# Earlier weight loads for the first feed-forward input projection, with staging tiles in the `act` pool shared with the half-sum buffers

A Trainium2 kernel in Tile, reviewed for correctness before it was run.

## The reference

~~~python
import jax, jax.numpy as jnp
from jax import lax
import numpy as np
D_MODEL = 1024
BATCH = 1
SEQ = 512
DEPTH = 2
HEAD_DIM = 64
MIX_WIDTH = D_MODEL
ATT_Q_HEADS = (MIX_WIDTH // 2) // HEAD_DIM
ATT_KV_HEADS = 2
ATT_GROUP = ATT_Q_HEADS // ATT_KV_HEADS
ATT_WIDTH = ATT_Q_HEADS * HEAD_DIM
ATT_KV_WIDTH = ATT_KV_HEADS * HEAD_DIM
WINDOW = 128
BLOCK = 128
RWKV_HEADS = (MIX_WIDTH // 4) // HEAD_DIM
RWKV_WIDTH = RWKV_HEADS * HEAD_DIM
DECAY_LORA = 64
ICLR_LORA = 64
GATE_LORA = 128
RWKV_GN_EPS = 64e-5
CONV_WIDTH = MIX_WIDTH - ATT_WIDTH - RWKV_WIDTH
CONV_K = 3
ATT_PROJ_WIDTH = ATT_WIDTH + 2 * ATT_KV_WIDTH
RWKV_SIZES = (RWKV_WIDTH, RWKV_WIDTH, RWKV_WIDTH, DECAY_LORA, ICLR_LORA, GATE_LORA)
RWKV_PROJ_WIDTH = 3 * RWKV_WIDTH + DECAY_LORA + ICLR_LORA + GATE_LORA
CONV_PROJ_WIDTH = 3 * CONV_WIDTH
PROJ_WIDTH = ATT_PROJ_WIDTH + RWKV_PROJ_WIDTH + CONV_PROJ_WIDTH
D_FF = 2816
N_MOD = 9
EPS = 1e-6
kernel_name = "hymba_style_hybrid_swa_rwkv7_shortconv_macaron_adaln"
def rms_norm(x, gain):
    xf = x.astype(jnp.float32)
    y = xf * lax.rsqrt(jnp.mean(xf * xf, axis=-1, keepdims=True) + EPS)
    return (y * gain.astype(jnp.float32)).astype(x.dtype)
def swiglu(x, w_in, w_out):
    gate, up = jnp.split(x @ w_in, 2, axis=-1)
    return (jax.nn.silu(gate) * up) @ w_out
def token_shift(p):
    return jnp.pad(p, ((0, 0), (1, 0), (0, 0)))[:, :-1]
def sliding_window_sink_attention(qkv, q_gain, k_gain, sinks):
    B, T, _ = qkv.shape
    nb = T // BLOCK
    q, k, v = jnp.split(qkv, [ATT_WIDTH, ATT_WIDTH + ATT_KV_WIDTH], axis=-1)
    q = rms_norm(q.reshape(B, T, ATT_Q_HEADS, HEAD_DIM), q_gain)
    k = rms_norm(k.reshape(B, T, ATT_KV_HEADS, HEAD_DIM), k_gain)
    v = v.reshape(B, T, ATT_KV_HEADS, HEAD_DIM)
    qb = q.reshape(B, nb, BLOCK, ATT_KV_HEADS, ATT_GROUP, HEAD_DIM)
    def band(z):
        zb = z.reshape(B, nb, BLOCK, ATT_KV_HEADS, HEAD_DIM)
        prev = jnp.pad(zb, ((0, 0), (1, 0), (0, 0), (0, 0), (0, 0)))[:, :-1]
        return jnp.concatenate([prev, zb], axis=2)
    kb, vb = band(k), band(v)
    scores = jnp.einsum('bnqhgd,bnkhd->bnhgqk', qb, kb).astype(jnp.float32) * (HEAD_DIM ** -0.5)
    blk = jnp.arange(nb)[:, None, None] * BLOCK
    q_pos = blk + jnp.arange(BLOCK)[None, :, None]
    k_pos = blk - BLOCK + jnp.arange(2 * BLOCK)[None, None, :]
    diff = q_pos - k_pos
    mask = (k_pos >= 0) & (diff >= 0) & (diff < WINDOW)
    scores = jnp.where(mask[None, :, None, None], scores, -jnp.inf)
    sink = sinks.astype(jnp.float32).reshape(ATT_KV_HEADS, ATT_GROUP)[None, None, :, :, None, None]
    sink = jnp.broadcast_to(sink, scores.shape[:-1] + (1,))
    probs = jax.nn.softmax(jnp.concatenate([scores, sink], axis=-1), axis=-1)[..., :-1]
    out = jnp.einsum('bnhgqk,bnkhd->bnqhgd', probs.astype(v.dtype), vb)
    return out.reshape(B, T, ATT_WIDTH)
def rwkv7_time_mix(p, mu, w0, w_w2, a0, w_a2, w_g2, k_k, k_a, r_k, gn_w, gn_b):
    B, T, _ = p.shape
    f32 = jnp.float32
    p = p + mu * (token_shift(p) - p)
    r, k, v, wd, ad, gd = jnp.split(p, np.cumsum(RWKV_SIZES)[:-1].tolist(), axis=-1)
    r, k, v = r.astype(f32), k.astype(f32), v.astype(f32)
    w_log = -jax.nn.softplus(-(w0 + jnp.tanh(wd) @ w_w2).astype(f32)) - 0.5
    decay = jnp.exp(-jnp.exp(w_log))
    a = jax.nn.sigmoid((a0 + ad @ w_a2).astype(f32))
    g = (jax.nn.sigmoid(gd) @ w_g2).astype(f32)
    kk = (k * k_k).reshape(B, T, RWKV_HEADS, HEAD_DIM)
    kk = kk / jnp.maximum(jnp.linalg.norm(kk, axis=-1, keepdims=True), 1e-12)
    k = k * (1.0 + (a - 1.0) * k_a)
    hs = lambda z: z.reshape(B, T, RWKV_HEADS, HEAD_DIM)
    r, k, v, a, decay = hs(r), hs(k), hs(v), hs(a), hs(decay)
    def step(S, inp):
        r_t, w_t, k_t, v_t, kk_t, a_t = inp
        s_kk = jnp.einsum('bhvk,bhk->bhv', S, kk_t)
        S = (S * w_t[:, :, None, :] - s_kk[..., None] * (kk_t * a_t)[:, :, None, :]
             + v_t[..., None] * k_t[:, :, None, :])
        return S, jnp.einsum('bhvk,bhk->bhv', S, r_t)
    xs = tuple(jnp.swapaxes(z, 0, 1) for z in (r, decay, k, v, kk, a))
    S0 = jnp.zeros((B, RWKV_HEADS, HEAD_DIM, HEAD_DIM), f32)
    _, y = lax.scan(step, S0, xs)
    y = jnp.swapaxes(y, 0, 1)
    mean = jnp.mean(y, axis=-1, keepdims=True)
    var = jnp.mean(jnp.square(y - mean), axis=-1, keepdims=True)
    y = ((y - mean) * lax.rsqrt(var + RWKV_GN_EPS)).reshape(B, T, RWKV_WIDTH) * gn_w + gn_b
    bonus = jnp.sum(r * k * r_k, axis=-1, keepdims=True) * v
    y = (y + bonus.reshape(B, T, RWKV_WIDTH)) * g
    return y.astype(p.dtype)
def short_conv_mix(p, conv_w):
    b_gate, c_gate, h = jnp.split(p, [CONV_WIDTH, 2 * CONV_WIDTH], axis=-1)
    u = c_gate * h
    y = lax.conv_general_dilated(u, conv_w[:, None, :].astype(u.dtype), window_strides=(1,),
                                 padding=[(CONV_K - 1, 0)], dimension_numbers=('NWC', 'WIO', 'NWC'),
                                 feature_group_count=CONV_WIDTH)
    return b_gate * y
def setup_inputs(seed: int = 0) -> dict:
    key = jax.random.key(seed)
    ks = iter(jax.random.split(key, 32))
    nrm = lambda shape, s: jax.random.normal(next(ks), shape, jnp.float32) * s
    L, D = DEPTH, D_MODEL
    return {
        'x': nrm((BATCH, SEQ, D), 1.0),
        'c': nrm((BATCH, D), 1.0),
        'w_ada': nrm((L, D, N_MOD * D), 0.1 * D ** -0.5),
        'b_ada': nrm((L, N_MOD * D), 0.01),
        'g_ffn1': 1.0 + nrm((L, D), 0.05),
        'w_ffn1_in': nrm((L, D, 2 * D_FF), D ** -0.5),
        'w_ffn1_out': nrm((L, D_FF, D), D_FF ** -0.5),
        'g_mix': 1.0 + nrm((L, D), 0.05),
        'w_mix_in': nrm((L, D, PROJ_WIDTH), D ** -0.5),
        'w_mix_out': nrm((L, MIX_WIDTH, D), MIX_WIDTH ** -0.5),
        'att_q_gain': 1.0 + nrm((L, HEAD_DIM), 0.05),
        'att_k_gain': 1.0 + nrm((L, HEAD_DIM), 0.05),
        'att_sinks': nrm((L, ATT_Q_HEADS), 1.0),
        'rwkv_mu': jax.random.uniform(next(ks), (L, RWKV_PROJ_WIDTH), jnp.float32),
        'rwkv_w0': jax.random.uniform(next(ks), (L, RWKV_WIDTH), jnp.float32, -6.0, -1.0),
        'rwkv_w_w2': nrm((L, DECAY_LORA, RWKV_WIDTH), 0.1 * DECAY_LORA ** -0.5),
        'rwkv_a0': nrm((L, RWKV_WIDTH), 0.1),
        'rwkv_a_w2': nrm((L, ICLR_LORA, RWKV_WIDTH), 0.1 * ICLR_LORA ** -0.5),
        'rwkv_g_w2': nrm((L, GATE_LORA, RWKV_WIDTH), GATE_LORA ** -0.5),
        'rwkv_k_k': 1.0 + nrm((L, RWKV_WIDTH), 0.1),
        'rwkv_k_a': 1.0 + nrm((L, RWKV_WIDTH), 0.1),
        'rwkv_r_k': nrm((L, RWKV_HEADS, HEAD_DIM), 0.1),
        'rwkv_gn_w': 1.0 + nrm((L, RWKV_WIDTH), 0.05),
        'rwkv_gn_b': nrm((L, RWKV_WIDTH), 0.01),
        'conv_w': nrm((L, CONV_K, CONV_WIDTH), CONV_K ** -0.5),
        'g_ffn2': 1.0 + nrm((L, D), 0.05),
        'w_ffn2_in': nrm((L, D, 2 * D_FF), D ** -0.5),
        'w_ffn2_out': nrm((L, D_FF, D), D_FF ** -0.5),
    }
def reference(x, c, w_ada, b_ada, g_ffn1, w_ffn1_in, w_ffn1_out, g_mix, w_mix_in, w_mix_out,
              att_q_gain, att_k_gain, att_sinks, rwkv_mu, rwkv_w0, rwkv_w_w2, rwkv_a0, rwkv_a_w2,
              rwkv_g_w2, rwkv_k_k, rwkv_k_a, rwkv_r_k, rwkv_gn_w, rwkv_gn_b, conv_w,
              g_ffn2, w_ffn2_in, w_ffn2_out):
    h = x
    B = x.shape[0]
    c_act = jax.nn.silu(c)
    for l in range(DEPTH):
        mod = (c_act @ w_ada[l] + b_ada[l]).reshape(B, N_MOD, D_MODEL)
        sh1, sc1, gt1, sh2, sc2, gt2, sh3, sc3, gt3 = [mod[:, i, None, :] for i in range(N_MOD)]
        hn = rms_norm(h, g_ffn1[l]) * (1.0 + sc1) + sh1
        h = h + 0.5 * (1.0 + gt1) * swiglu(hn, w_ffn1_in[l], w_ffn1_out[l])
        hn = rms_norm(h, g_mix[l]) * (1.0 + sc2) + sh2
        proj = hn @ w_mix_in[l]
        p_att, p_rwkv, p_conv = jnp.split(proj, [ATT_PROJ_WIDTH, ATT_PROJ_WIDTH + RWKV_PROJ_WIDTH], axis=-1)
        y_att = sliding_window_sink_attention(p_att, att_q_gain[l], att_k_gain[l], att_sinks[l])
        y_rwkv = rwkv7_time_mix(p_rwkv, rwkv_mu[l], rwkv_w0[l], rwkv_w_w2[l], rwkv_a0[l], rwkv_a_w2[l],
                                rwkv_g_w2[l], rwkv_k_k[l], rwkv_k_a[l], rwkv_r_k[l], rwkv_gn_w[l], rwkv_gn_b[l])
        y_conv = short_conv_mix(p_conv, conv_w[l])
        mixed = jnp.concatenate([y_att, y_rwkv, y_conv], axis=-1) @ w_mix_out[l]
        h = h + (1.0 + gt2) * mixed
        hn = rms_norm(h, g_ffn2[l]) * (1.0 + sc3) + sh3
        h = h + 0.5 * (1.0 + gt3) * swiglu(hn, w_ffn2_in[l], w_ffn2_out[l])
    return h
_drawn_inputs = setup_inputs
def setup_inputs(seed=0):
    import zlib
    import numpy as np
    out = dict(_drawn_inputs(seed))
    spreads = {}
    factors = {'att_q_gain': 6.777,
     'att_k_gain': 7.327,
     'att_sinks': 12.419,
     'rwkv_w_w2': 8.0,
     'rwkv_a0': 3.526,
     'rwkv_a_w2': 3.645,
     'rwkv_gn_w': 3.338,
     'rwkv_gn_b': 8.0}
    for name, (base, spread) in spreads.items():
        noise = np.random.default_rng([zlib.crc32(name.encode()), seed]).standard_normal(out[name].shape)
        drawn = base * np.exp(spread * noise) if base else spread * noise
        out[name] = __import__('jax').numpy.asarray(drawn.astype(out[name].dtype))
    for name, factor in factors.items():
        out[name] = (out[name] * factor).astype(out[name].dtype)
    return out
~~~

## The kernel before

This version passed the check below.

Parts that the change does not touch are left out, as marked.

~~~python
import math
from contextlib import nullcontext
import concourse.bass as bass
import concourse.tile as tile
from concourse import mybir
from concourse._compat import with_exitstack
F32 = mybir.dt.float32
F32R = mybir.dt.float32r
I32 = mybir.dt.int32
AF = mybir.ActivationFunctionType
ALU = mybir.AluOpType
AXL = mybir.AxisListType
ORDER = mybir.DependencyInfo(mybir.DependencyClass.NoSync, mybir.DependencyReason.DATA)
SYNC = mybir.DependencyInfo(mybir.DependencyClass.Sync, mybir.DependencyReason.DATA)
P = 128
D = 1024
T = 512
L = 2
KD = D // P
FF = 2816
NF = FF // P
EPS = 1e-6
GN_EPS = 64e-5
NB = T // P
CH = 64
NC = T // CH
HB = math.exp(-0.5) / 2
BASE = 16
PAD = 24
PLAN = """
# ... lines 31 to 38 left out
HALF = {"a": slice(0, KD // 2), "b": slice(KD // 2, KD)}
BANK = ("r0", "r0", "mm", "r1", "r1", "mm")
GROUPS = ((0, 12), (12, 22))
STEP = 0.65
PACE = {"rwkv": 1.1, "att": 1.0, "LT": 1.0}
LOG = False
# ... lines 45 to 50 left out
PAR, NPAR = _columns((
# ... lines 52 to 55 left out
CON, NCON = _columns((
# ... lines 57 to 60 left out
def trunk_kernel(ctx, tc, ins, out, layers=L, phases=("ffn1", "mix", "ffn2")):
    nc = tc.nc
    PSUM = bass.MemoryType.PSUM
    const = ctx.enter_context(tc.tile_pool(name="const", bufs=1))
    small_ = ctx.enter_context(tc.tile_pool(name="small", bufs=2))
    hp_ = ctx.enter_context(tc.tile_pool(name="hres", bufs=1))
    wp = ctx.enter_context(tc.tile_pool(name="wp", bufs=3))
    hnp = [ctx.enter_context(tc.tile_pool(name=n, bufs=KD)) for n in ("hnp", "hnp2")]
    sp = ctx.enter_context(tc.tile_pool(name="sp", bufs=2))
    ps = ctx.enter_context(tc.tile_pool(name="ps", bufs=4, space=PSUM))
    dram = ctx.enter_context(tc.tile_pool(name="dram", bufs=1, space=bass.MemoryType.DRAM))
    tt, stt, ts = nc.vector.tensor_tensor, nc.vector.scalar_tensor_tensor, nc.vector.tensor_scalar
    act, mm = nc.scalar.activation, nc.tensor.matmul
    def E(name="e", dt=F32):
        return sp.tile([P, T], dt, name=name, tag="e", bufs=4)
    BANKS = ("mm", "r0", "r1", "x")
    turn = [0]
    def psum(shape, name, tag="x"):
        return ps.tile(shape, F32, name=name, tag=tag, bufs=2)
    def psmm(tags=("mm",)):
        turn[0] += 1
        return psum([P, T], "ps_mm", tags[turn[0] % len(tags)])
    def weave(x):
        return x.rearrange("p (b a) -> p a b", b=2)
# ... lines 85 to 97 left out
    def mm3(acc, w, k, x, sl, start, stop):
        wH, wL, xH, xL = w[0][:, k], w[1][:, k], weave(x[0][:, sl]), weave(x[1][:, sl])
        acc = paired(acc)
        mm(acc, wH, xH, start=start, stop=False)
        mm(acc, wH, xL, start=False, stop=False)
        latest["large"] = mm(acc, wL, xH, start=False, stop=stop)
    latest = {}
    def queue_behind(name):
        return tc.issue_after(latest[name].ins) if name in latest else nullcontext()
    def split(hi, lo, src, behind=None):
        a, d = behind or (None, None)
        with queue_behind(a):
            nc.scalar.copy(hi, src)
        with queue_behind(d):
            return nc.vector.tensor_sub(lo, src, hi.bitcast(F32))
    ALL = slice(0, T)
    HALVES = (slice(0, T // 2), slice(T // 2, T))
    rows = (slice(0, CH), slice(CH, P))
    cT = const.tile([P, KD], F32, name="cT")
    nc.sync.dma_start(cT, ins["cT"])
    con = const.tile([P, NCON], F32, name="con")
    nc.sync.dma_start(con[:, :P], ins["con"][:, :P])
    h = []
    for i in range(0, KD, 2):
        t = hp_.tile([P, 2, T], F32, name=f"h{i}")
        nc.sync.dma_start(t, ins["xT"][i // 2])
        h += [t[:, 0], t[:, 1]]
    par = const.tile([P, L, NPAR], F32, name="par")
    nc.sync.dma_start(par, ins["par"])
    const.tile([P, PAD], F32, name="pad")
    cact = const.tile([P, KD], F32, name="cact")
    act(cact, cT, AF.Silu)
    ones_f = sp.tile([P, P], F32, name="ones_f", tag="e", bufs=4)
    nc.vector.memset(ones_f, 1.0)
    ones_r = const.tile([P, P], F32R, name="ones_r")
# ... lines 133 to 136 left out
    for name, v in (("eps", EPS), ("eps64", 64 * EPS), ("gneps", GN_EPS), ("nhb", -HB)):
        t = const.tile([P, 1], F32, name=f"v_{name}")
# ... lines 139 to 157 left out
    silu_c = dram.tile([P, D], F32, name="silu_c", tag="silu_c")
    def ada_crep(pool):
        c = pool.tile([P, D], F32, name="crep", tag="crep", bufs=1)
        nc.sync.dma_start(c, silu_c)
        return c
    def ada_load(w):
        nc.gpsimd.dma_start(w, ins["wadaT"][todo[0]])
        return w, todo.pop(0)
    def ada_sums(cols, crep, behind=None):
        with tc.issue_after(behind.ins) if behind else nullcontext():
            for m, (w, (l, i, k)) in enumerate(cols):
                if (l, i) not in mod:
                    mod[l, i] = const.tile([P, KD], F32, name=f"mod{l}_{i}")
                ada_dot(mod[l, i][:, k : k + 1], w, crep)
                k0 = k if m == 0 or k == 0 else k0
                if k == KD - 1 or m == len(cols) - 1:
                    v = mod[l, i][:, k0 : k + 1]
                    tt(v, v, prm(l, "b_ada")[:, i * KD + k0 : i * KD + k + 1], ALU.add)
    def ada_steps(pool, crep, n, behind=None):
        cols = []
        for _ in todo[:n]:
            ada_turn[0] += 1
            cols.append(ada_load(pool.tile([P, D], F32, name="wada", tag=("first", "third", "sum1")[ada_turn[0] % 3], bufs=1)))
        ada_sums(cols, crep, behind)
    def ada_until(pool, crep, l, i):
        while todo and todo[0] <= (l, i, KD - 1):
            ada_steps(pool, crep, 1)
    def new_ss():
        return sp.tile([P, T], F32, name="ss", tag="ss")
    def add_ss(ss, i, sl=ALL):
        if ss is None:
            return
        if i == 0:
# ... lines 191 to 198 left out
    def norm(l, g, ish, isc, ss):
        hn = [tuple(hnp[k // 4].tile([P, T], F32R, name=n, tag="hn") for n in ("hnH", "hnL")) for k in range(KD)]
        gm = small_.tile([P, KD], F32, name="gmod", tag="gmod")
# ... lines 202 to 204 left out
        def stats(sl, sqs):
            pt = psum([P, 2], "ps_ss")
            for b in range(2):
                cols = slice(b * P, (b + 1) * P)
                parts = [ss[:, sl][:, cols]] + [sq[:, cols] for sq in sqs]
                for n, x in enumerate(parts):
                    mm(pt[:, b : b + 1], x, ones[:, :1], start=n == 0, stop=n == len(parts) - 1)
            r = E("rstd")[:, :2]
            latest["act"] = act(r, pt, AF.Sqrt, bias=vals["eps"], scale=1.0 / D)
            latest["dve"] = nc.vector.reciprocal(r, r)
            rstd[sl.start] = r
        def spread(sl):
            r, pt = rstd[sl.start], psum([P, T // 2], "ps_rstd", "r0" if sl.start else "x")
            for b in range(2):
                mm(pt[:, b * P : (b + 1) * P], r[:, b : b + 1].to_broadcast([P, P]), cst("ident"), start=True, stop=True, is_transpose=True)
            rstd[sl.start] = pt
        def apply(sl, ks=range(KD)):
            for i in ks:
                a, b, sh = hn[i][0][:, sl], hn[i][1][:, sl], mod[l, ish][:, i : i + 1]
                t = E("hn_t")[:, : T // 2]
                stt(t, h[i][:, sl], gm[:, i : i + 1], rstd[sl.start], ALU.mult, ALU.mult)
                latest["act"] = latest["norm_act"] = act(a, t, AF.Identity, bias=sh)
                latest["dve"] = latest["norm_dve"] = stt(b, t, sh, a.bitcast(F32), ALU.add, ALU.subtract)
        return hn, scale, stats, spread, apply
    loads = []
    def load_w(src, n=KD, raw=None, pair=None, behind=None):
        w = raw or wp.tile([P, KD, P], F32, name="wraw", tag="wraw", bufs=2)
        wH, wL = pair or (wp.tile([P, KD, P], F32R, name=x, tag=x, bufs=4) for x in ("wH", "wL"))
        loads.append(nc.sync.dma_start(w[:, :n], src))
        latest["w"] = split(wH[:, :n], wL[:, :n], w[:, :n], behind)
        return wH, wL
    def projector(srcs, hn, tags, pts=None, ahead=0, ready=(), first=("mm", "mm", "r1")):
        ws = list(ready)
        def fetch(n):
            places = {3: ("norm_act", "norm_dve"), 4: ("act", "dve")} if ready else {}
            ws.extend(load_w(s, behind=places.get(len(ws))) for s in srcs[len(ws) : n])
        if pts is None:
            fetch(3)
            pts = [psum([P, T], "ps_mm", tag) for tag in first]
            for sl in HALVES:
                for k in range(KD):
                    for w, pt in zip(ws, pts):
                        mm3(pt[:, sl], w, k, hn[k], sl, k == 0 and sl is HALVES[0], k == KD - 1 and sl is HALVES[1])
                    yield
            whole = [Woven(pt, 2) for pt in pts]
        else:
            ws.extend(None for _ in pts)
            whole = [Woven(pt) for pt in pts]
        n0 = len(pts)
        fetch(n0 + ahead)
        yield from whole
        for n in range(n0, len(srcs)):
            fetch(n + 1 + ahead)
            w = ws[n]
            pt = psmm(tags)
            for k in range(KD):
                mm3(pt, w, k, hn[k], ALL, k == 0, k == KD - 1)
                yield
            yield Woven(pt)
    def residual(pt, i, gate, ss, sl=ALL):
        hs = inorder(h[i][:, sl])
        done = stt(hs, Woven(pt).view, gate[:, i : i + 1], hs, ALU.mult, ALU.add)
        add_ss(ss, i, sl)
        return done
    def last_residual(pt, i, gate, ss, sl):
        residual(pt, i, gate, None, sl)
        return None if ss is None else square(i, sl)
    def ffn(l, w_in, w_pair, w_out, hn, im, ss, need, then, first, ready, coming):
        H2 = T // 2
        lo_, hi_ = HALVES
        with tc.tile_pool(name="act", bufs=1) as ap_:
            com = {n: tuple(ap_.tile([P, 4, H2], F32R, name=x, tag="com", bufs=8) for x in ("comH", "comL")) for n in ("P1", "P2", "T3", "T4")}
            n_first = 2 if first is None else 4
            tiles = (t for t in projector([w_in[l, j, g] for j in range(2 * n_first) for g in range(2)], hn, BANKS[:3], first, 1, ready) if t is not None)
            xs, waiting, done, after, second = {}, [], [None], [None], [None]
            def flush():
                for f in waiting:
                    done[0] = f()
                waiting.clear()
            def hl(w, add_to=None):
                pair = tuple(wp.tile([P, KD, P], F32R, name=x, tag=x, bufs=4) for x in ("wH", "wL"))
                parted = split(*pair, w)
                if add_to is not None:
                    with tc.issue_after(parted.ins):
                        tt(add_to, add_to, w, ALU.add)
                return pair
            def raw(src, tag=None):
                w = (ap_.tile if tag else wp.tile)([P, KD, P], F32, name=tag or "wraw", tag=tag or "wraw", bufs=1 if tag else 2)
                with tc.issue_after(after[0].ins) if after[0] else nullcontext():
                    nc.sync.dma_start(w, src)
                return w
            def plus(w, src):
                nc.gpsimd.dma_start(w, src, accum_op=ALU.add)
            def new_x(p):
                X = tuple(ap_.tile([P, 2, T], F32R, name=x, tag="act", bufs=12) for x in ("actH", "actL"))
                for i in range(2):
                    xs[2 * p + i] = tuple(x[:, i] for x in X)
                return X
            rows_, sums = [], {}
            def whole(n):
                for k in (2 * n, 2 * n + 4):
                    x = ap_.tile([P, 2, T], F32, name="x", tag="act", bufs=12)
                    for i in range(2):
                        tt(x[:, i], *(t.bitcast(F32) for t in hn[k + i]), ALU.add)
                    rows_.append(x)
            def combine(name):
                tags = {"P1": "crep", "P2": "sum1", "T3": "crep"}
                if n_first == 4:
                    tags.update(P1="first", T3="first")
                q = sums["P2"] if name == "T4" else ap_.tile([P, 4, H2], F32, name="q", tag=tags[name], bufs=1)
                sums[name] = q
                for n in range(2):
                    x1, x2, y = rows_[2 * n], rows_[2 * n + 1], q[:, 2 * n : 2 * n + 2]
                    if name == "P1":
                        tt(y, x1[:, :, lo_], x1[:, :, hi_], ALU.subtract)
                    elif name == "P2":
                        stt(y, x2[:, :, hi_], -1.0, sums["P1"][:, 2 * n : 2 * n + 2], ALU.mult, ALU.subtract)
                    elif name == "T3":
                        tt(y, x2[:, :, hi_], x1[:, :, hi_], ALU.subtract)
                    else:
                        stt(y, y, -1.0, x2[:, :, lo_], ALU.mult, ALU.subtract)
                split(*com[name], q)
            P1, P2, T3, T4 = ([tuple(t[:, k] for t in com[n]) for k in range(4)] for n in ("P1", "P2", "T3", "T4"))
            B11, B21, B22 = ([tuple(t[:, sl] for t in hn[k0 + k]) for k in range(4)] for k0, sl in ((0, lo_), (4, lo_), (4, hi_)))
            def prod(pt, w, x, start):
                for i in range(2):
                    acc = paired(pt[:, i])
                    for k in range(4):
                        wH, wL = (t[:, 4 * i + k] for t in w)
                        xH, xL = weave(x[k][0]), weave(x[k][1])
                        mm(acc, wH, xH, start=start and i + k == 0, stop=False, skip_group_check=True)
                        mm(acc, wH, xL, start=False, stop=False, skip_group_check=True)
                        mm(acc, wL, xH, start=False, stop=k == 3, skip_group_check=True)
            def put(X, sl, x):
                nc.scalar.copy(X[0][:, :, sl], x)
                return tt(X[1][:, :, sl], x, X[0][:, :, sl].bitcast(F32), ALU.subtract)
            def pair_in(p):
                A = lambda g, kh: w_pair[l, p, g, kh]
                turns = ("r0", "r1") if p % 2 else ("r1", "r0")
                pD, pF, pG = (psum([P, 2, H2], n, t) for n, t in zip(("ps_d", "ps_f", "ps_g"), ("mm",) + turns))
                vD, vF, vG = (t.rearrange("p i (a b) -> p i b a", b=2) for t in (pD, pF, pG))
                flat = lambda t: t.rearrange("p i (b a) -> p i b a", b=2)
                X = new_x(p)
                half_ = lambda n: E(n).rearrange("p (i t) -> p i t", i=2)
                S = raw(A(1, 0), ("sum0", "sum1")[p % 2])
                plus(S, A(1, 1))
                with tc.issue_after(second[0].ins) if second[0] else nullcontext():
                    first_sum = hl(S)
                prod(pF, first_sum, P1, True)
                up = half_("up")
                nc.scalar.copy(flat(up), vF)
                a11 = raw(A(0, 0), "first")
                prod(pD, hl(a11, S), B11, True)
                s1 = half_("s1")
# ... lines 359 to 362 left out
                second[0] = nc.scalar.copy(flat(s2), vD)
                a12 = raw(A(0, 1))
                prod(pG, hl(a12, S), B21, True)
                gate = half_("gate")
                tt(flat(gate), vG, flat(s1), ALU.add)
                act(gate, gate, AF.Silu)
                S3 = raw(A(0, 0), "third")
                plus(S3, A(1, 0))
                prod(pD, hl(S3), T3, False)
                tt(flat(up), vD, flat(up), ALU.add)
                with tc.issue_after(copied.ins):
# ... lines 374 to 379 left out
                def rest():
                    prod(pD, hl(raw(A(1, 1))), T4, False)
                    tt(flat(gate), vD, flat(gate), ALU.mult)
                    return put(X, lo_, gate)
                waiting.append(rest)
            turn_ = [0]
            def pieces(i, g, j0, j1):
                n = (j1 - j0) // 2
                for k0 in (j0, j0 + n):
                    turn_[0] += 1
                    w = None
                    if g and (turn_[0] - 2 * KD - 1) % 6 > 1:
                        w = ap_.tile([P, KD, P], F32, name="wraw", tag="com", bufs=8)
                    elif not g and i < 7 and turn_[0] % 3 == 0:
                        w = ap_.tile([P, KD, P], F32, name="wraw", tag="sum0", bufs=1)
                    yield k0, n, load_w(w_out[l, i, :, k0 : k0 + n], n, w)
            late = ((5, 0), (7, 1), (10, "P1"), (12, "P2"), (13, "T3"), (14, "T4"))
            early = ((0, 0), (3, 1), (3, "P1"), (4, "P2"), (5, "T3"), (5, "T4"))
            when = late if n_first == 4 else early
            def beside(m):
                for m_, n in when:
                    if m_ == m:
                        with queue_behind("w" if n_first == 2 and m else None):
                            (combine if type(n) is str else whole)(n)
            crep = ada_crep(ap_) if n_first == 4 else None
            for g, (j0, j1) in enumerate(GROUPS):
                for p in range(j0 // 2, j1 // 2):
                    if p < n_first:
                        X = new_x(p)
                        for j in (2 * p, 2 * p + 1):
                            pg = next(tiles)
                            beside(2 * j)
                            pu = next(tiles)
                            s = E("silu")
                            act(pg.like(s), pg.view, AF.Silu)
                            for seen, part in pu.pieces(s):
                                stt(part, part, -1.0, seen, ALU.mult, ALU.mult)
                            nc.scalar.copy(xs[j][0], s)
                            behind = tt(xs[j][1], s, xs[j][0].bitcast(F32), ALU.subtract)
                            beside(2 * j + 1)
                            if n_first == 4:
                                ada_steps(ap_, crep, (0, 0, 0, 3, 3, 2, 0, 0)[j], latest["w"] if j == 3 else behind)
                    else:
                        after[0] = None if g or p > n_first + 1 else loads[-2]
                        pair_in(p)
                        after[0] = None
                flush()
                if g and ss is not None:
                    act(E("none")[:, :1], xs[j1 - 1][0][:, :1].bitcast(F32), AF.Sqrt, bias=vals["eps"], scale=0.0)
                if todo and not crep:
                    with tc.issue_after(loads[-1].ins):
                        crep = ada_crep(ap_)
                if g == 0:
                    cg = small_.tile([P, KD], F32, name="cg", tag="cg")
                    if n_first == 4:
                        ada_until(ap_, crep, l, im + 2)
                k1 = 0
                for i in range(KD - 2 * g):
                    if i < 7 - g:
                        many = 3 * (i < 6) if not g else (2, 3, 3, 3, 3, 2)[i] if n_first == 4 else (3, 3, 3, 2, 2, 2)[i]
                        ada_steps(ap_, crep, many, done[0])
                    if g == 0:
                        k0, k1 = k1, KD if not todo or todo[0] > (l, im + 2, KD) else todo[0][2]
                        if k1 > k0:
                            ts(cg[:, k0:k1], mod[l, im + 2][:, k0:k1], -0.5, -0.5, ALU.mult, ALU.add)
                    pt = psmm(BANKS[:3])
                    for k0_, n, w in pieces(i, g, j0, j1):
                        for k in range(n):
# ... lines 448 to 451 left out
            for i in (6, 7):
                for j in (j0, j0 + n):
                    pair = tuple(ap_.tile([P, KD, P], F32R, name=x, tag="com", bufs=8) for x in ("wH", "wL"))
                    last[i, j] = load_w(w_out[l, i, :, j : j + n], n, None, pair)
            raws, nxt = [], []
            for w, t in zip(coming, ("first", "third", "sum1")):
                raws.append(ap_.tile([P, KD, P], F32, name="wraw", tag=t, bufs=1))
                loads.append(nc.sync.dma_start(raws[-1], w))
            def next_weights(n):
                for w in raws[len(nxt) : n]:
                    nxt.append(tuple(wp.tile([P, KD, P], F32R, name=x, tag=x, bufs=4) for x in ("wH", "wL")))
                    split(*nxt[-1], w, ("act", "dve"))
            ada_until(ap_, crep, *need)
            stats, spread, apply = then()
            sqs = []
            for sl in HALVES:
                for i in (6, 7):
                    pt = psmm(BANKS[1:3])[:, : T // 2]
                    for j in range(j0, j1):
                        mm3(pt, last[i, j0 + (j - j0) // n * n], (j - j0) % n, xs[j], sl, j == j0, j == j1 - 1)
                        if sl is HALVES[1]:
                            if (i, j) == (6, j0 + 5):
                                stats(HALVES[0], sqs)
# ... lines 475 to 478 left out
                    if i == 6:
                        residual(pt, i, cg, ss, sl)
                        if sl is HALVES[0]:
                            next_weights(1)
                    else:
# ... lines 484 to 488 left out
    def mix(l, hn, ss, mp, then, ready):
        wi, wo1, wo2 = ins["wmi"], ins["wmo1"], ins["wmo2"]
        def small(name, w, bufs=2):
            return mp.tile([P, w], F32, name=name, tag=name, bufs=bufs)
        def pair(name):
            pool = hnp[name in ("y4", "y5", "yr")]
            return tuple(pool.tile([P, T], F32R, name=name + n, tag="hn") for n in "HL")
        def S(q, name, shape=(P, T)):
            return mp.tile(list(shape), F32, name=f"{name}{q}", tag=f"s{q}", bufs=8)
        def U(q, name, shape):
            return mp.tile(shape, F32, name=f"{name}{q}", tag=f"u{q}", bufs=4)
        def EQ(q, name):
            return mp.tile([P, T], F32, name=name, tag=f"e{q}", bufs=2)
        def EA(name):
            return mp.tile([P, T], F32, name=name, tag="ea", bufs=3)
        def A(name):
            return mp.tile([P, T], F32, name=name, tag="att", bufs=2)
        def headsum(src, name, tag="x"):
            pt = psum([P, T], name, tag)
            mm(pt, cst("bones"), src, start=True, stop=True)
            return pt
        chunks = lambda t: t.rearrange("p (c t) -> p c t", t=CH)
        blocks = lambda t: t.rearrange("p (b c) -> p b c", c=P)
        lw = mp.tile([P, 2 * P], F32, name="lw", tag="lw")
        nc.sync.dma_start(lw, ins["lora"][l])
        mu, cwp = prm(l, "mu"), prm(l, "cw")
        cm = small_.tile([P, KD], F32, name="cm", tag="cg")
# ... lines 516 to 519 left out
        def shifted(pt, j, z):
            act(pt.like(z), pt.view, AF.Copy, scale=got["om"][:, j : j + 1])
            w = T // (2 * pt.parts)
            for b in range(2 * pt.parts):
                later = z[:, b * w + 1 : min(b * w + w + 1, T)]
                seen = pt.view[:, b] if pt.parts == 1 else pt.view[:, b // 2, b % 2]
                stt(later, seen[:, : later.shape[1]], mu[:, j : j + 1], later, ALU.mult, ALU.add)
            return z
        lead = [None]
        def pe(*args, **kw):
            m = mm(*args, **kw)
            if lead[0] is not None:
                tc.add_manual_dep(m.ins, lead[0].ins.name, ORDER, reason="a step stands behind the large products before it")
                lead[0] = None
            return m
        def turn_(pt, x):
            for b in range(NB):
                pe(pt[:, b], x[:, b * P : (b + 1) * P], cst("ident"), start=True, stop=True, is_transpose=True)
        def roots(srcs, name, bias, scale, low=None):
            n = len(srcs)
            pt = psum([P, n, NB, 2], name)
            for i, x in enumerate(srcs):
                for b in range(NB):
                    pe(pt[:, i, b], x[:, b * P : (b + 1) * P], cst("bones2")[:, :2], start=True, stop=True)
            r = small(name, n * NB * 2).rearrange("p (n b g) -> p n b g", n=n, g=2)
            if low is not None:
                ts(r, pt, low, None, ALU.max)
                act(r, r, AF.Sqrt)
# ... lines 548 to 559 left out
        def products():
            tiles = projector([wi[l, n] for n in range(20)], hn, ("mm",), ahead=1, ready=ready, first=("mm", "r1", "r1"))
            def tile_():
                pt = None
                while pt is None:
                    pt = next(tiles)
                    if pt is None:
                        yield
                return pt
# ... lines 569 to 576 left out
            tt(gqk, prm(l, "qg"), prm(l, "kg"), ALU.mult)
            got.update(om=om, w0h=w0h, a0h=a0h, omka=omka)
            got["lo"] = shifted(pt, 6, S(1, "lo"))
            act(got["lo"][:64], got["lo"][:64], AF.Tanh)
# ... lines 581 to 597 left out
            V = blocks(A("V"))
            nc.scalar.copy(V, pv)
            qr = mp.tile([P, 4, T], F32, name="qr", tag="qr")
# ... lines 601 to 632 left out
            act(small("root", 1), root[:, :1], AF.Exp, bias=vals["eps"], scale=0.0)
            got.update(kt=kt, V=V, qr=qr, rq=rq)
            done.add("att")
            for q in range(2):
# ... lines 637 to 641 left out
            gd = shifted((yield from tile_()), 7, mp.tile([P, T], F32, name="gd", tag="gd"))
# ... lines 643 to 646 left out
            for q in range(2):
# ... lines 648 to 653 left out
                cv = mp.tile([P, T], F32, name="conv_y", tag="cv", bufs=1) if q == 0 else EA("conv_y")
# ... lines 655 to 658 left out
                tt(pt.like(cv), pt.view, pt.like(cv), ALU.mult)
                yc.append(cv)
            xs = [pair(f"y{k}") for k in range(6)]
            for k in (4, 5):
                split(*xs[k], yc[k - 4])
            done.add("in")
            begun = [(load_w(wo1[l, i, :, :6], 6), psmm()) for i in range(2)]
            for i in range(2):
                for k in (4, 5):
                    mm3(begun[i][1], begun[i][0], k, xs[k], ALL, k == 4, False)
                    yield
            while "ya" not in done:
                yield "stuck"
            for k in range(4):
                split(*xs[k], qr[:, k])
            got["xs"] = xs
            ws = [w for w, _ in begun]
            for i in range(KD - 2):
                if i:
                    ws.append(load_w(wo1[l, i + 1, :, :6], 6) if i + 1 < KD - 2 else load_w(wo1[l, 6]))
                w, pt = ws[i], begun[i][1] if i < 2 else psmm()
                for k in (4, 5, 0, 1, 2, 3)[2 * (i < 2) :]:
                    mm3(pt, w, k, xs[k], ALL, k == 4, k == 3)
                    yield
                added = residual(pt, i, cm, None)
                if i == 0:
                    assert "o" in done
                    cols = []
                    crep = mp.tile([P, 2, D], F32, name="crep", tag="qr")[:, 0]
# ... lines 688 to 690 left out
                if 2 <= i < 5:
                    ada_sums(cols[:2], crep, added)
                    del cols[:2]
            last = [(6, ws[6], psmm()), (7, load_w(wo1[l, 7]), psmm())]
            got["last"] = last
            for i, w, pt in last:
# ... lines 697 to 700 left out
        def inverse():
            LT = got["LT"]
            NM = CH // BASE
            square = lambda t: t[:, : BASE * BASE].rearrange("p (t u) -> p t u", u=BASE)
            G, V_ = square(EQ(0, "G")), square(EQ(1, "inv"))
            NE, PM = 2 * NB, BASE * (CH + 1)
            PE_ = 2 * NM * PM
            dl = dram.tile([2 * NE * PE_], F32, name="dl", tag="dl", bufs=2)
# ... lines 709 to 718 left out
            for s in range(BASE - 1):
                n = BASE - 1 - s
                t = mp.tile([P, BASE * BASE // 4], F32, name="elim", tag="elim", bufs=2)[:, : n * (s + 1)].rearrange("p (t u) -> p t u", u=s + 1)
# ... lines 722 to 725 left out
            C = EQ(0, "C").rearrange("p (q n u) -> p q n u", q=4, u=BASE)
            di = dram.tile([2 * NE, 2 * NM * BASE, BASE], F32, name="di", tag="di", bufs=2)
            nc.gpsimd.dma_start(di.rearrange("n (m t) u -> (n m) t u", t=BASE), V_)
            nc.gpsimd.dma_start(C[:, :2].rearrange("p q n u -> p (q n) u"), di.rearrange("n p u -> p n u"))
            C_ = [C[:, q] for q in range(2)]
            yield 0, 12.5
            T_, TT = ([S(q, n, (P, 2, NB, CH)) for q in range(2)] for n in ("T", "TT"))
            msk = cst("diag").rearrange("p (m u) -> p m u", u=BASE).unsqueeze(1).to_broadcast([P, 2 * NB, NM, BASE])
            for q in range(2):
                T4 = T_[q].rearrange("p e b (m u) -> p (e b) m u", u=BASE)
                tt(T4, C_[q].unsqueeze(2).to_broadcast([P, 2 * NB, NM, BASE]), msk, ALU.mult)
                nc.vector.transpose(TT[q].rearrange("p e b t -> p (e b t)"), T_[q].rearrange("p e b t -> p (e b t)"))
            got.update(T=T_, TT=TT)
            yield 0, 3.0
            done.add("T")
        def rwkv():
            lo, omka = got["lo"], got["omka"]
            cw = [slice(q * P, (q + 1) * P) for q in range(2)]
            R = ("r0", "r1")
# ... lines 745 to 750 left out
            def banks(name):
                return [psum([P, T], name, R[q]) for q in range(2)]
            def sums(src, name, qs, tags=R):
                pt = [psum([P, T], name, t) for t in tags]
                for q in qs:
                    pe(pt[q], cst("bones"), src[q], start=True, stop=True)
                return pt
            sq = [EQ(q, "kksq") for q in range(2)]
# ... lines 759 to 762 left out
            for sl in HALVES:
                for q in range(2):
                    for e, pt in enumerate((pw, pa)):
                        pe(pt[q][:, sl], lw[rows[e], cw[q]], lo[rows[e], sl], start=sl is HALVES[0], stop=sl is HALVES[1])
            a_, Pt, pc, iP, kk = ([None, None] for _ in range(5))
            d0 = [EQ(q, "decay") for q in range(2)]
# ... lines 769 to 785 left out
            AR = [U(q, "AR", [P, 2, NC, CH]) for q in range(2)]
# ... lines 787 to 798 left out
            B_, K_ = ([U(q, n, [P, 2, NB, 2, CH]) for q in range(2)] for n in "BK")
            both_masks = con[:, CON["su"][0] : CON["iu"][1]]
            def pairs(src, to, a0, a1):
                n, qs = a1 - a0, both()
                pts = [[psum([P, NB, n * CH], "ps_c", R[q]) for _ in range(2)] for q in range(2)]
                for q in qs:
                    for b in range(NB):
                        for c in range(2):
                            m = 2 * b + c
                            for e in (1, 0):
                                pe(pts[q][e][rows[c], b], src[q][rows[e], m * CH : (m + 1) * CH], AR[q][rows[e], a0:a1, m], start=True, stop=True)
                msk = both_masks[:, a0 * CH : a1 * CH].unsqueeze(1).to_broadcast([P, NB, n * CH])
                for q in qs:
# ... lines 812 to 818 left out
            def invert():
                T_, TT = got["T"], got["TT"]
                X = [S(q, "X", (P, 2, NB, CH)) for q in range(2)]
# ... lines 822 to 845 left out
            LT = [B[:, :, :, 0] for B in B_]
# ... lines 847 to 853 left out
            AX = [U(q, "AX", [P, 2, NB, 2, CH]) for q in range(2)]
# ... lines 855 to 864 left out
            yield 1.8, 3.4
            while "r" not in done:
                yield 0, STEP
            bo = [S(q, "bonus") for q in range(2)]
# ... lines 869 to 876 left out
            inv = invert()
            while "v" not in done:
                yield next(inv) if "T" in done else (0, STEP)
            qs = both()
# ... lines 881 to 902 left out
            yield 1.4, 3.0
            while "T" not in done:
                yield 0, STEP
            yield from inv
            TT = got["TT"]
# ... lines 908 to 918 left out
            GT, N, RT = ([chunks(S(q, n)) for q in range(2)] for n in ("GT", "N", "RT"))
# ... lines 920 to 973 left out
            gw = mp.tile([P, 2 * P], F32, name="gw", tag="lw")
            nc.sync.dma_start(gw, ins["gw2"][l])
            act(small("root", 1), sq[qs[1]][:, :1], AF.Sqrt, bias=vals["eps"], scale=0.0)
            yield 1.8, 3.2
# ... lines 978 to 991 left out
        def attention():
            kt, V, qr, rq = got["kt"], got["V"], got["qr"], got["rq"]
            snk = prm(l, "sinks").rearrange("p (i g) -> p g i", g=2)
            def scores(b):
                qs = slice(b * P, (b + 1) * P)
                both = [mp.tile([P, 4, P], F32, name="Sc", tag="Sc", bufs=2) for _ in range(2)]
# ... lines 998 to 1031 left out
            def together(m, other, kind=ORDER):
                if other is not None:
                    tc.add_manual_dep(m.ins, other.ins.name, kind, reason="both groups run together")
# ... lines 1035 to 1129 left out
    def begin(pool):
        hn = [tuple(hnp[k // 4].tile([P, T], F32R, name=n, tag="hn") for n in ("hnH", "hnL")) for k in range(KD)]
        g1 = prm(0, "g1")
        bsh, bsc = (prm(0, "b_ada")[:, i * KD : (i + 1) * KD] for i in range(2))
        col = {n: pool.tile([P, KD], F32, name=n, tag=n) for n in ("gb", "sc", "sh", "gm0", "sh0")}
        behind = {}
        def pin(e, m):
            if e in behind:
                tc.add_manual_dep(m.ins, behind[e].ins.name, ORDER, reason="the opening keeps its order")
# ... lines 1139 to 1141 left out
        def fetch(token):
            n = int(token[1])
            if token[0] == "a":
                w = wa[n] = pool.tile([P, 2 * D], F32, name="wada", tag="wada", bufs=4)
                pin("SP", nc.sync.dma_start(w, ins["wa0"][n]))
            else:
                if n not in wf:
                    wf[n] = pool.tile([P, KD, P], F32, name="wfirst", tag="wfirst", bufs=6)
# ... lines 1150 to 1155 left out
        cz = pool.tile([P, KD, CH // 2], F32, name="cz", tag="cz")
# ... lines 1157 to 1159 left out
        crep = pool.tile([P, D], F32, name="crep", tag="crep")
# ... lines 1161 to 1166 left out
        for i in range(KD):
            sqs[i] = pool.tile([P, T], F32, name="sqs", tag="z", bufs=KD)
# ... lines 1169 to 1182 left out
        r = pool.tile([P, P], F32, name="rstd_t", tag="rstd_t")
# ... lines 1184 to 1195 left out
        def step(token):
# ... lines 1197 to 1208 left out
            if kind in ("wH", "wL"):
                n, part_ = int(k[0]), HALF[k[1]]
                if n not in ws:
                    home, bufs = (wp, 4) if n < 4 else (pool, 2)
                    ws[n] = tuple(home.tile([P, KD, P], F32R, name=x, tag=x, bufs=bufs) for x in ("wH", "wL"))
# ... lines 1214 to 1224 left out
            if kind == "z":
                zs[k] = pool.tile([P, T], F32, name="z", tag="z", bufs=KD)
# ... lines 1227 to 1238 left out
            elif kind == "part":
                part[k] = pool.tile([P, 2 * P], F32, name="part", tag="part", bufs=2)
# ... lines 1241 to 1258 left out
        tc.add_manual_dep(kept.ins, behind["DVE"].ins.name, SYNC, reason="after the opening's loads")
        return hn, [pts[n] for n in range(6)]
    with tc.tile_pool(name="first", bufs=1) as fp:
        hn, first = begin(fp)
    ready = ()
    for n, (l, p) in enumerate(seq):
# ... lines 1265 to 1278 left out
        if p == "mix":
            with tc.tile_pool(name="mix", bufs=1) as mp:
# ... lines 1281 to 1340 left out
def kernel(**inputs):
# ... lines 1342 to 1346 left out
    ins = {k[3:]: nc.dram_tensor(k, v.shape, mybir.dt.from_np(v.dtype), kind="ExternalInput").ap() for k, v in arrays.items()}
    out = nc.dram_tensor("out", (KD, P, T), F32, kind="ExternalOutput").ap()
# ... lines 1349 to 1353 left out
~~~

## The change

In the opening feed-forward block, the raw weights for input tiles 8 to 13 should start their DMA up to three tiles earlier than before. They land in the "com" slots, which stay idle until the P1/P2/T3/T4 combinations are made. `projector` gains a `home` callback that supplies those tiles, and `load_w` gains `landed` so that it only splits a weight already fetched. The scratch tile for T3 is moved off the "first" slot.

~~~diff
--- before.py
+++ after.py
@@ -226,19 +226,26 @@
                 latest["act"] = latest["norm_act"] = act(a, t, AF.Identity, bias=sh)
                 latest["dve"] = latest["norm_dve"] = stt(b, t, sh, a.bitcast(F32), ALU.add, ALU.subtract)
         return hn, scale, stats, spread, apply
     loads = []
-    def load_w(src, n=KD, raw=None, pair=None, behind=None):
-        w = raw or wp.tile([P, KD, P], F32, name="wraw", tag="wraw", bufs=2)
+    def load_w(src, n=KD, raw=None, pair=None, behind=None, landed=None):
+        w = landed or raw or wp.tile([P, KD, P], F32, name="wraw", tag="wraw", bufs=2)
         wH, wL = pair or (wp.tile([P, KD, P], F32R, name=x, tag=x, bufs=4) for x in ("wH", "wL"))
-        loads.append(nc.sync.dma_start(w[:, :n], src))
+        if landed is None:
+            loads.append(nc.sync.dma_start(w[:, :n], src))
         latest["w"] = split(wH[:, :n], wL[:, :n], w[:, :n], behind)
         return wH, wL
-    def projector(srcs, hn, tags, pts=None, ahead=0, ready=(), first=("mm", "mm", "r1")):
-        ws = list(ready)
+    def projector(srcs, hn, tags, pts=None, ahead=0, ready=(), first=("mm", "mm", "r1"), home=None):
+        ws, sooner = list(ready), {}
         def fetch(n):
             places = {3: ("norm_act", "norm_dve"), 4: ("act", "dve")} if ready else {}
-            ws.extend(load_w(s, behind=places.get(len(ws))) for s in srcs[len(ws) : n])
+            for m in range(len(ws), min(n + 3, len(srcs))):
+                raw = home(m) if home and m not in sooner else None
+                if raw is not None:
+                    sooner[m] = raw
+                    loads.append(nc.sync.dma_start(raw, srcs[m]))
+            for m in range(len(ws), min(n, len(srcs))):
+                ws.append(load_w(srcs[m], behind=places.get(m), landed=sooner.get(m)))
         if pts is None:
             fetch(3)
             pts = [psum([P, T], "ps_mm", tag) for tag in first]
             for sl in HALVES:
@@ -274,9 +281,11 @@
         lo_, hi_ = HALVES
         with tc.tile_pool(name="act", bufs=1) as ap_:
             com = {n: tuple(ap_.tile([P, 4, H2], F32R, name=x, tag="com", bufs=8) for x in ("comH", "comL")) for n in ("P1", "P2", "T3", "T4")}
             n_first = 2 if first is None else 4
-            tiles = (t for t in projector([w_in[l, j, g] for j in range(2 * n_first) for g in range(2)], hn, BANKS[:3], first, 1, ready) if t is not None)
+            def home(n):
+                return ap_.tile([P, KD, P], F32, name="wraw", tag="com", bufs=8) if 8 <= n < 14 else None
+            tiles = (t for t in projector([w_in[l, j, g] for j in range(2 * n_first) for g in range(2)], hn, BANKS[:3], first, 1, ready, home=home if n_first == 4 else None) if t is not None)
             xs, waiting, done, after, second = {}, [], [None], [None], [None]
             def flush():
                 for f in waiting:
                     done[0] = f()
@@ -309,9 +318,9 @@
                     rows_.append(x)
             def combine(name):
                 tags = {"P1": "crep", "P2": "sum1", "T3": "crep"}
                 if n_first == 4:
-                    tags.update(P1="first", T3="first")
+                    tags.update(P1="first")
                 q = sums["P2"] if name == "T4" else ap_.tile([P, 4, H2], F32, name="q", tag=tags[name], bufs=1)
                 sums[name] = q
                 for n in range(2):
                     x1, x2, y = rows_[2 * n], rows_[2 * n + 1], q[:, 2 * n : 2 * n + 2]
~~~

## The check

The check is the build for the chip, then a run in the instruction-level simulator with its race detector on. The run must end, and the outputs must be finite and agree with the reference within bounds. The ways it can end:

A. it passes
B. a data race: two accesses to the same memory (SBUF, PSUM or DRAM) that nothing orders, a PSUM bank conflict among them
C. a semaphore race: a wait that different increments can meet, or an increment or clear that is not ordered with a wait and can change what the wait sees
D. deadlock or hang: instructions wait on each other for ever, whether the build finds the cycle, the simulator stops, or the run times out
E. NaN or inf turns up in an output or on the way
F. wrong values: finite, but they differ from the reference by more than the check allows
G. a read of memory that was never written or still holds another tile's data, or an access out of bounds
H. the build refuses the kernel: no space, an operand or instruction that the hardware rules do not allow, or a check of the builder such as low-precision accumulation
I. the chip stops the program with an error

## The review, before the run

**"com" slots.** The tag has 8 slots of 4096 bytes. The `com` tiles are [P,4,256] fp32r and the new `wraw` tiles are [P,8,128] fp32, so the sizes match.

The `com` tiles are created first but take slots only at their first write. With six tiles in `first`, `n0 = 6`. `fetch(7)` covers m = 6..9 and sends 8 and 9 home. n = 6, 7, 8, 9 add 10, 11, 12, 13. All six DMAs are therefore traced before `beside(10)` first writes P1.

P1 takes the two free slots. P2 (12) needs homes 8 and 9, T3 (13) needs 10 and 11, and T4 (14) needs 12 and 13. The split of weight 13 is traced at n = 12 through `fetch(14)`, before T4. Every home tile's last reader precedes the write that needs its slot, so this reuse has no cycle.

**`load_w` and `fetch`.** `landed` skips the second DMA, and the split reads the tile that `sooner[m]` wrote. The dependency on the DMA is tracked by tile. `sooner` prevents a double fetch, and `min(n, len(srcs))` matches the old slice. In `mix` and the other blocks `home` is None, so behaviour is unchanged.

**`loads[-2]`.** Weights 14 and 15 are still the last two appended, so `after[0] = ... loads[-2]` still means weight 14.

**T3 scratch slot.** This place deserves the least trust. For `n_first == 4` the tags were P1="first", P2="sum1", T3="first". `tags.update(P1="first")` now leaves T3 at its base value, "crep".

For `n_first == 2` that is sound, because `crep` is loaded only after the flush (`if todo and not crep`). For `n_first == 4` the line `crep = ada_crep(ap_) if n_first == 4 else None` runs before the group loop. It allocates from the same pool with `tag="crep", bufs=1`, so there is one slot.

Lifetime of `crep`: the first phase uses it for 3+3+2 = 8 columns at j = 3, 4, 5. It is never reloaded, since `not crep` is false. It is read again by `ada_steps(ap_, crep, many, done[0])`, where `many` is 3 for six trips of g = 0 and 2,3,3,3,3,2 for g = 1. That is up to 34 more columns. Two layers of nine modulations make 144 columns, and the opening plus these 8 cover about 24, so `todo` is far from empty.

T3's `q` is first written at `beside(13)`, in j = 6, ahead of all those reads. It needs the slot, and the slot is released only after every reader of `crep`. Those readers cannot move ahead:
- `ada_sums` runs under `tc.issue_after(behind.ins)`, with `behind = done[0]`.
- That `put` needs `pD`, which includes `prod(pD, hl(S3), T3, False)`.
- That product reads `com["T3"]`, written by `split(*com[name], q)` from T3's `q`.

The cycle is: `q` waits for the release of `crep`; the release waits for the later `ada_dot` reads; those wait for `done[0]`; `done[0]` waits for the T3 product; the product waits for `q`. No reordering of ready work breaks it. A second "crep" slot in the `act` pool, or a reload of `crep` after T3, could break it. Neither is in the change.

**Other risks.** PSUM use, matmul flags and banks are untouched. No semaphore is written by hand. Space does not grow: every tag already existed at 4096 bytes per slot. Arithmetic is the same, so values would agree if the kernel could be scheduled. A stale read of `crep` is unlikely, because the release waits for all accessors.

Chances: A 4%, B 1%, C 0%, D 91%, E 0%, F 1%, G 1%, H 2%, I 0%.

Forecast: D

## The result

The version deadlocked.

~~~text
DeadlockException: Deadlock detected!
Tile q_907 (needed by I-908, InstTensorTensor from kernel.py::332) is waiting for a slot of tag 'crep' of pool 'act' (bufs=1); all of that tag's slots are held by crep_558.
Tile sum1_1182 (needed by I-1183, InstDMACopy from kernel.py::303) is waiting for a slot of tag 'sum1' (without tag= or offset=, a tile's tag is its name) of pool 'act' (bufs=1); all of that tag's slots are held by q_866.
Tile wada_1444 (needed by I-1445, InstDMACopy from kernel.py::164) is waiting for a slot of tag 'first' of pool 'act' (bufs=1); all of that tag's slots are held by first_1215.
Tile wada_1446 (needed by I-1447, InstDMACopy from kernel.py::164) is waiting for a slot of tag 'third' of pool 'act' (bufs=1); all of that tag's slots are held by third_1345.
Tile wraw_1410 (needed by I-1411, InstDMACopy from kernel.py::303) is waiting for a slot of tag 'wraw' (without tag= or offset=, a tile's tag is its name) of pool 'wp' (bufs=2); all of that tag's slots are held by wraw_1248, wraw_1311.
Tile wraw_1603 (needed by I-1606, InstDMACopy from kernel.py::234) is waiting for a slot of tag 'sum0' of pool 'act' (bufs=1); all of that tag's slots are held by wraw_1517.
If the tiles on a line above must be live at the same time, raise bufs= for their tag or give some of them another tag.
  line 1358, in kernel: with tile.TileContext(nc) as tc:
~~~

## The repair

A later version passed the same check. Against the failing version:

~~~diff
--- before.py
+++ after.py
@@ -423,18 +423,20 @@
                             act(pg.like(s), pg.view, AF.Silu)
                             for seen, part in pu.pieces(s):
                                 stt(part, part, -1.0, seen, ALU.mult, ALU.mult)
                             nc.scalar.copy(xs[j][0], s)
                             behind = tt(xs[j][1], s, xs[j][0].bitcast(F32), ALU.subtract)
                             beside(2 * j + 1)
                             if n_first == 4:
                                 ada_steps(ap_, crep, (0, 0, 0, 3, 3, 2, 0, 0)[j], latest["w"] if j == 3 else behind)
                     else:
+                        if p == n_first == 4 and not g:
+                            crep = None
                         after[0] = None if g or p > n_first + 1 else loads[-2]
                         pair_in(p)
                         after[0] = None
                 flush()
                 if g and ss is not None:
                     act(E("none")[:, :1], xs[j1 - 1][0][:, :1].bitcast(F32), AF.Sqrt, bias=vals["eps"], scale=0.0)
                 if todo and not crep:
                     with tc.issue_after(loads[-1].ins):
                         crep = ada_crep(ap_)
~~~

## Why

**The fault.** The change replaces `tags.update(P1="first", T3="first")` with `tags.update(P1="first")`. T3 now keeps the base tag in `tags = {"P1": "crep", "P2": "sum1", "T3": "crep"}` also when `n_first == 4`. In that block the one "crep" slot (`bufs=1`) is already taken, and its tile still has readers to come.

**Code order.**
1. `crep = ada_crep(ap_) if n_first == 4 else None` stands before the group loop. This is the holder, `crep_558`.
2. `ada_steps` reads it at j = 3, 4 and 5, for 3, 3 and 2 columns.
3. `beside(13)` runs in trip j = 6 and makes T3's `q`. This is the waiter, `q_907`. Its first write is the `tt` of the T3 branch, which matches InstTensorTensor in the report.
4. `pair_in` runs for p = 4 and 5, then `flush()`.
5. `crep` is still set, so `if todo and not crep:` loads nothing. `ada_until(ap_, crep, l, im + 2)` and `ada_steps(ap_, crep, many, done[0])` are still handed the tile of step 1.

**The cycle.** `q_907` waits until `crep_558` is released, and that release needs every accessor, those of step 5 included. They stand behind step 3 by two routes.
- Sums under `tc.issue_after(behind.ins)` follow `done[0]`. For the first trip that is a `put` whose value needs `prod(pD, hl(S3), T3, False)`, and this product reads the split of `q_907`.
- The columns themselves need slots. `wada_1444` waits for "first", held by `first_1215`, and `wada_1446` for "third", held by `third_1345`.

The "sum1" line closes the second route. `q_866` is P2's `q`, the only `q` with that tag in this block. T4 uses it again through `sums["P2"]`. T4's split writes "com" tiles, which come after T3's in that tag, so `q_866` stays held behind T3. `sum1_1182` waits for it. Only odd p makes a tile of that name, and the first paired odd p is 5. The add of `hl(a11, S)` needs that sum, so "first" is not freed. The "wraw" and "sum0" lines are further back in the same jam. The "com" step is read from the code; the report lists no "com" tile.

**The repair.** It has two lines, `if p == n_first == 4 and not g:` and `crep = None`. They drop the old tile before p = 4. At j = 6 and 7 `ada_steps` gets n = 0 and traces nothing, so the last reader of `crep_558` is now at j = 5, ahead of T3. After the flush, the existing `if todo and not crep:` loads a fresh tile from `silu_c`. The slot then passes in order from old `crep` to T3's `q` to new `crep`. This is a cure, paid for with one more DMA; no check is relaxed. The `and not g` has no effect, since p = 4 lies only in group 0.

The `home`, `landed` and `fetch` lines are no cause. The repair leaves them as they are, and that version passed.

**Not settled.** Giving T3 back the "first" tag together with the earlier loads is not run. Neither is a second "crep" slot, whose space is not counted here. Whether either route alone would have closed the cycle was not run.

## On a chip

No program reaches a chip: the exception is raised while the kernel is built, at `with tile.TileContext(nc) as tc:`, so the fault costs a build and harms no data. This rests on the tool message and the code; nothing shown says what would happen with the slot wait removed.

## The review in hindsight

The review was right in letter and place. The deciding step was to ask what T3's tag falls back to once its override is deleted, and then to list the readers of `crep` that come after T3: "It is never reloaded, since `not crep` is false." It also named a reload after T3 as one way out, and the repair takes that way.

Its list of later readers leaves out `ada_until`, which is handed `crep` too but traces no reader in this block. The conclusion did not need it, since one held reader is enough to keep the slot. `ada_until` calls `ada_steps(pool, crep, 1)` with no `behind`, so any readers it traced would not be held by that edge. The tool shows the other hold: the `wada` tiles cannot get the "first" and "third" slots, which tiles of `pair_in` hold, with "sum1" jammed behind P2's `q`. The `tag=("first", "third", "sum1")` in `ada_steps` and the tags in `pair_in` showed this before any run. The count of "about 24" columns done by then also leans on lines that are left out, though the conclusion did not need it exact.

## What to carry to other kernels

When a change removes an override of a tag, look up the tag it falls back to, and for a tag with one slot list every tile in code order with its first write and its last reader. If a later tile's first write comes before the last reader of the tile in the slot, and that reader depends on the later tile through data, an ordering edge or another tag's slots, the build deadlocks. Dropping the Python handle and loading the data again after the borrower, as the repair does, can end the first tile's lifetime ahead of the borrower's first write; check that no later code still uses the old tile and that the source of the reload still holds the data. In a report of many tags, look first for a line whose holder has readers that the code places after the waiter's first write; the others may only queue behind it.
